# A change to a kernel

A Trainium2 kernel in raw Bass. Each change is traced through the code before it is run; then its result is given, and at the end why.

## The inputs

From the reference program:

~~~python
D_MODEL = 1024
BATCH = 1
SEQ = 512
DEPTH = 1
D_A = D_MODEL
CONV_A_WIDTH = 3
D_R = (D_MODEL * 5) // 4
N_RG_BLOCKS = 10
RG_BLOCK = D_R // N_RG_BLOCKS
CONV_R_WIDTH = 4
RG_C = 8.0
SPLITS = (D_A, 2 * D_A, 3 * D_A, 3 * D_A + D_R, 3 * D_A + 2 * D_R, 3 * D_A + 2 * D_R + D_MODEL)
D_IN = 3 * D_A + 2 * D_R + 2 * D_MODEL
N_EXPERTS = 16
N_GROUPS = 4
EXPERTS_PER_GROUP = N_EXPERTS // N_GROUPS
TOP_K = 2
D_FF_EXPERT = D_MODEL // 2
DN_ALPHA = (2.0 * DEPTH) ** 0.25
DN_BETA = (8.0 * DEPTH) ** -0.25
LN_EPS = 1e-5
kernel_name = 'hybrid_conv_rglru_grouped_moe_deepnorm'
_drawn_inputs = setup_inputs
def setup_inputs(seed: int = 0) -> dict:
    key = jax.random.key(seed)
    ks = jax.random.split(key, 24)
    def nrm(k, shape, scale):
        return jax.random.normal(k, shape, jnp.float32) * scale
    u = jax.random.uniform(ks[10], (DEPTH, D_R), jnp.float32, minval=0.9, maxval=0.999)
    p = u ** (1.0 / RG_C)
    rg_lambda = jnp.log(p) - jnp.log1p(-p)
    return {
        'x': nrm(ks[0], (BATCH, SEQ, D_MODEL), 1.0),
        'w_in': nrm(ks[1], (DEPTH, D_MODEL, D_IN), D_MODEL ** -0.5),
        'conv_a_w': nrm(ks[2], (DEPTH, CONV_A_WIDTH, D_A), CONV_A_WIDTH ** -0.5),
        'w_branch_a': nrm(ks[3], (DEPTH, D_A, D_MODEL), DN_BETA * D_A ** -0.5),
        'conv_r_w': nrm(ks[4], (DEPTH, CONV_R_WIDTH, D_R), CONV_R_WIDTH ** -0.5),
        'conv_r_b': nrm(ks[5], (DEPTH, D_R), 0.01),
        'w_rg_a': nrm(ks[6], (DEPTH, N_RG_BLOCKS, RG_BLOCK, RG_BLOCK), RG_BLOCK ** -0.5),
        'b_rg_a': nrm(ks[7], (DEPTH, N_RG_BLOCKS, RG_BLOCK), 0.01),
        'w_rg_x': nrm(ks[8], (DEPTH, N_RG_BLOCKS, RG_BLOCK, RG_BLOCK), RG_BLOCK ** -0.5),
        'b_rg_x': nrm(ks[9], (DEPTH, N_RG_BLOCKS, RG_BLOCK), 0.01),
        'rg_lambda': rg_lambda,
        'w_branch_r': nrm(ks[11], (DEPTH, D_R, D_MODEL), DN_BETA * D_R ** -0.5),
        'w_out': nrm(ks[12], (DEPTH, D_MODEL, D_MODEL), DN_BETA * D_MODEL ** -0.5),
        'ln1_g': 1.0 + nrm(ks[13], (DEPTH, D_MODEL), 0.02),
        'ln1_b': nrm(ks[14], (DEPTH, D_MODEL), 0.02),
        'w_router': nrm(ks[15], (D_MODEL, N_EXPERTS), D_MODEL ** -0.5),
        'b_router': nrm(ks[16], (N_EXPERTS,), 0.01),
        'w_exp_gate': nrm(ks[17], (DEPTH, N_EXPERTS, D_MODEL, D_FF_EXPERT), D_MODEL ** -0.5),
        'w_exp_up': nrm(ks[18], (DEPTH, N_EXPERTS, D_MODEL, D_FF_EXPERT), D_MODEL ** -0.5),
        'w_exp_down': nrm(ks[19], (DEPTH, N_EXPERTS, D_FF_EXPERT, D_MODEL), DN_BETA * D_FF_EXPERT ** -0.5),
        'ln2_g': 1.0 + nrm(ks[20], (DEPTH, D_MODEL), 0.02),
        'ln2_b': nrm(ks[21], (DEPTH, D_MODEL), 0.02),
    }
def setup_inputs(seed=0):
    import zlib
    import numpy as np
    out = dict(_drawn_inputs(seed))
    spreads = {}
    factors = {'b_rg_a': 84.043, 'b_rg_x': 32.393, 'ln2_g': 25.722, 'ln2_b': 23.947, 'conv_r_b': 2.717}
    for name, (base, spread) in spreads.items():
        noise = np.random.default_rng([zlib.crc32(name.encode()), seed]).standard_normal(out[name].shape)
        drawn = base * np.exp(spread * noise) if base else spread * noise
        out[name] = __import__('jax').numpy.asarray(drawn.astype(out[name].dtype))
    for name, factor in factors.items():
        out[name] = (out[name] * factor).astype(out[name].dtype)
    return out
~~~

## The kernel

This version passes the check below. Parts that the changes do not touch are left out, as marked.

~~~python
from contextlib import ExitStack
import concourse.bass as bass
from concourse import mybir
P = 128
F32 = mybir.dt.float32
F32R = mybir.dt.float32r
BF16 = mybir.dt.bfloat16
I32 = mybir.dt.int32
U32 = mybir.dt.uint32
ACT = mybir.ActivationFunctionType
ALU = mybir.AluOpType
AX = mybir.AxisListType.X
ds = bass.ds
# ... lines 14 to 19 left out
        self.eng, self.sem, self.n = eng, sem, 0
    def link(self, ins):
        ins.then_inc(self.sem, 1)
        self.n = self.n + 1
        self.eng.wait_ge(self.sem, self.n)
# ... lines 25 to 30 left out
def trunk_moe(nc, x, w_in, conv_a_w, w_branch_a, conv_r_w, conv_r_b, w_rg_a, b_rg_a, w_rg_x, b_rg_x,
              rg_lambda, w_branch_r, w_out, ln1_g, ln1_b, w_router, b_router,
              w_exp_gate, w_exp_up, w_exp_down, ln2_g, ln2_b, out):
    _, S, D = x.shape
    DR = conv_r_b.shape[1]
    NE, DF = w_exp_gate.shape[1], w_exp_gate.shape[3]
    GRP = 4
    NG = NE // GRP
    KD, KR, KF = D // P, DR // P, DF // P
    TT = S // P
    ALPHA = 2.0 ** 0.25
    BLOCKS = NE + (2 * S - 1) // (P + 1)
    ROWS = 2 * S
# ... lines 44 to 59 left out
    out2 = out.rearrange("a s d -> (a s) d")
    win_v = w_in[0].rearrange("(k p) n -> p k n", p=P)
# ... lines 62 to 70 stand in the diff
            return nc.alloc_sbuf_tensor_at(name, shape, dt, offset=base + int(kib * KIB))
        def sem(name):
            return ctx.enter_context(nc.semaphore(name))
# ... lines 74 to 82 left out
        zero = at("zero", 92, [P, D])
# ... lines 84 to 86 left out
        rows = at("rows", 102, [P, P])
# ... lines 88 to 100 left out
        x1 = at("x1", 186, [P, TT, D])
        ident = at("ident", 202, [P, P])
        before = at("before", 202.5, [P, P])
        ones = at("ones", 203, [P, P])
        chan = at("chan", 203.5, [P, P])
        wr = at("wr", 204, [P, KD, NE])
# ... lines 107 to 109 left out
        stat = at("stat", 206, [P, 48])
        dest = at("dest", 205.1875, [P, 2, TT], U32)
# ... lines 112 to 123 stand in the diff
        r4 = [at(f"r4_{i}", 159.5 + 0.0625 * i, [P, TT, NG]) for i in range(8)]
        r1 = [at(f"r1_{i}", 160 + 0.015625 * 2 * i, [P, TT]) for i in range(16)]
# ... lines 126 to 128 left out
        chosen = at("chosen", 155.75, [P, 2, TT, NE])
        rowsum = at("rowsum", 161.75, [P, 2, TT])
# ... lines 131 to 136 stand in the diff
        o_hi = [at(f"o_hi{h}", o, [P, KD, S], F32R) for h, o in enumerate([76, 106])]
        o_lo = [at(f"o_lo{h}", o, [P, KD, S], F32R) for h, o in enumerate([0, 122])]
        st1 = at("st1", 207, [P, TT, 20])
        est = [at(f"est{s}", o, [P, 4, DF]) for s, o in enumerate([16, 24, 32, 40, 106, 114])]
        ehi = [at(f"ehi{s}", o, [P, 4, DF], F32R) for s, o in enumerate([48, 64, 76, 0, 122, 170])]
        elo = [at(f"elo{s}", o, [P, 4, DF], F32R) for s, o in enumerate([56, 96, 84, 8, 130, 178])]
        xe = [at("xe0", 138, [P, D]), at("xe1", 92, [P, D])]
# ... lines 144 to 148 left out
        hb = at("hb", 152, [P, DF])
        hT_hi = at("hT_hi", 154, [P, KF, P], F32R)
        hT_lo = at("hT_lo", 156, [P, KF, P], F32R)
# ... lines 152 to 156 left out
        pairs = [ctx.enter_context(nc.psum_tensor(f"ps{n}", [P, 2, S], F32)) for n in "CDAB"]
        psC = pairs[0:2]
        psA, psB = ([pair[:, i, :] for i in range(2)] for pair in pairs[2:4])
# ... lines 160 to 167 left out
        masks = sem("masks")
# ... lines 169 to 222 left out
        folding = sem("folding")
        fold_t = sem("fold_t")
        x1_done = sem("x1_done")
        x1_t = sem("x1_t")
        x1T_done = sem("x1T_done")
        logit_done = sem("logit_done")
# ... lines 229 to 232 left out
        dest_done = sem("dest_done")
        plan_done = sem("plan_done")
# ... lines 235 to 241 stand in the diff
        pick_t = sem("pick_t")
        pick_done = sem("pick_done")
# ... lines 244 to 253 left out
        d_used = sem("d_used")
        xe_landed = [sem(f"xe_landed{p}") for p in range(2)]
# ... lines 256 to 267 left out
        y_evac = sem("y_evac")
# ... lines 269 to 276 left out
        C_CR = lambda k, j: 3 * KD + k * KR + j
# ... lines 278 to 283 left out
        def load_expert(sp, b, s, expert=None, again=False):
            if again or b > 0:
                if s < 4:
                    sp.wait_ge(gu_lo, b * 4 + (s - 3))
                else:
                    sp.wait_ge(d_lo, b * 2 + (s - 5))
            if expert is not None:
                sp.wait_ge(gu_lo, 4 * NE)
# ... lines 292 to 301 stand in the diff
            def load_x(t):
                sp.dma_start(x1[:, t, :], x2[t * P:(t + 1) * P, :]).then_inc(x_landed[t], 16)
            def load(N, p, src, K=KD):
                if not (isinstance(N, int) and N < 2):
                    sp.wait_ge(w_lo, N - 1)
                    sp.sem_inc(sp_step, 1)
                sp.dma_start(wst[p][:, 0:K, :], src).then_inc(w_landed[p], 16)
            def part(view, c0, j):
                if isinstance(j, int):
                    return view[:, :, c0 + j * P:c0 + (j + 1) * P]
                return view[:, :, ds(j * P + c0, P)]
# ... lines 313 to 326 left out
            for src, n in ((conv_a_w[0].rearrange("k (j c) -> (k j) c", c=P), 3 * KD),
# ... lines 328 to 333 left out
                sp.dma_start(rows[r:r + n, :], src).then_inc(rows_landed, 16)
# ... lines 335 to 372 left out
            for q, v in enumerate((ln1_g, ln1_b)):
                sp.dma_start(ln1_gb[q][:], v.to_broadcast([P, D])).then_inc(ln1_landed, 16)
            load_out(7)
            for s in (2, 3):
                load_expert(sp, 0, s)
            for s in range(2):
                load_expert(sp, 1, s)
# ... lines 380 to 398 stand in the diff
                for s in (4, 5):
                    load_expert(sp, b - 1, s, again=True)
            for s in (4, 5):
                load_expert(sp, NE - 1, s)
# ... lines 403 to 409 left out
            for n, v in enumerate((ln2_g, ln2_b)):
                sp.dma_start(ln2_gb[:, n, :], v.to_broadcast([P, D])).then_inc(ln2_landed, 16)
# ... lines 412 to 414 left out
            for t in range(TT):
                for n in range(2):
                    sp.dma_start(yg[:, n, t, :], ys[n * S + t * P:n * S + (t + 1) * P, :]).then_inc(got[t], 16)
# ... lines 418 to 422 left out
        def _(pool):
            nc.gpsimd.memset(ones[:], 1.0).then_inc(pool_step, 1)
            nc.gpsimd.memset(zero[:], 0.0).then_inc(pool_step, 1)
# ... lines 426 to 430 left out
            nc.gpsimd.affine_select(out=ident[:], in_=ones[:], compare_op=ALU.is_equal, fill=0.0,
                                    base=0, pattern=[[-1, P]], channel_multiplier=1).then_inc(masks, 1)
            nc.gpsimd.affine_select(out=before[:], in_=ones[:], compare_op=ALU.is_gt, fill=0.0,
                                    base=0, pattern=[[1, P]], channel_multiplier=-1).then_inc(masks, 1)
            pool.wait_ge(masks, 2)
# ... lines 436 to 460 stand in the diff
                                        in_=yb[b % 2][:], in_offset=None, bounds_check=ROWS - 1,
                                        oob_is_err=False).then_inc(y_stored[b % 2] if b < NE - 1 else more_stored, 16)
# ... lines 463 to 469 stand in the diff
                    pool.indirect_dma_start(
                        out=tab, out_offset=bass.IndirectOffsetOnAxis(ap=dest[:, n, t:t + 1], axis=0),
                        in_=pick[:, n, t, :], in_offset=None).then_inc(scat, 16)
# ... lines 473 to 486 stand in the diff
                with pool.Fori(0, more) as i:
                    pool.wait_ge(more_stored, i * 16 + 16)
                    pool.wait_ge(xe_t, i + NE)
                    pool.dma_start(cur[:], tab[ds(i * P + NE * P, P), :]).then_inc(cur_landed, 16)
                    pool.wait_ge(cur_landed, i * 16 + 16)
                    pool.sem_inc(pool_step, 1)
                    pool.indirect_dma_start(out=xe[0][:], out_offset=None, in_=x1d,
                                            in_offset=bass.IndirectOffsetOnAxis(ap=cur[:, 0:1].bitcast(U32), axis=0)
# ... lines 495 to 501 stand in the diff
        def _(pe):
            def x_back(t):
# ... lines 504 to 506 left out
                for k in range(KD):
                    mm = pe.transpose(psC[t % 2][:, k // 4, (k % 4) * P:(k % 4 + 1) * P],
                                      x1[:, t, k * P:(k + 1) * P], ident[:])
                mm.then_inc(xt_t, 1)
# ... lines 511 to 521 left out
            pe.wait_ge(masks, 1)
# ... lines 523 to 533 left out
            pe.transpose(psB[0][:, 0:NROW], rows[0:NROW, :], ident[0:NROW, 0:NROW]).then_inc(chan_t, 1)
            def product(bank, stat, moving, K, ready=None):
                (s_hi, s_lo), (m_hi, m_lo) = stat, moving
                for k in range(K):
# ... lines 538 to 541 left out
                    mm = pe.matmul(bank, s_lo[:, k, :], m_hi[:, k, :], start=False, stop=(k == K - 1))
# ... lines 543 to 550 left out
            def rg(j, p, first=False):
# ... lines 552 to 555 left out
                for n in range(2):
                    pe.matmul(psB[n], rg_hi[p][:, n, :], xc_hi[:], start=True, stop=False)
                    pe.matmul(psB[n], rg_hi[p][:, n, :], xc_lo[:], start=False, stop=False)
                    mm = pe.matmul(psB[n], rg_lo[p][:, n, :], xc_hi[:], start=False, stop=True)
                mm.then_inc(rg_done, 1)
# ... lines 561 to 583 left out
            for N0, bank, moving, read, K in (
# ... lines 585 to 587 left out
                    (N_GR, psB, (xT_hi, xT_lo), gr_read, KD),
                    (N_BR, psA, (hg_hi, hg_lo), mf_done, KR)):
                if N0 == N_GA:
                    pe.wait_ge(ya_done, KD)
# ... lines 592 to 602 stand in the diff
                n = KR if N0 == N_YR else KD
                for p in range(2):
                    tile(N0 + p, p, bank[p], moving, K, ready=u_l if N0 + p == N_BA else None)
                    if N0 + p == N_BA:
                        pe.wait_ge(u_done, KD)
                with pe.Fori(1, n // 2) as i:
# ... lines 609 to 615 stand in the diff
                for k in range(KD):
                    if t == 0:
                        if h == 0:
# ... lines 619 to 626 stand in the diff
                                   stop=(k == KD - 1))
                mm.then_inc(o_done, 1)
            def r_back(t, h):
                pe.wait_ge(r_done, h * TT + t + 1)
                for k in range(4 * h, 4 * h + 4):
                    mm = pe.transpose(out_ps[t][:, h, (k % 4) * P:(k % 4 + 1) * P],
                                      x1[:, t, k * P:(k + 1) * P], ident[:])
                return mm
            def rows_back(t):
                r_back(t, 0)
                r_back(t, 1).then_inc(x1_t, 1)
# ... lines 638 to 640 left out
            def router_part(t, ks):
                for k in ks:
                    mm = pe.matmul(logit_ps[t], x1T[:, t, k, :], wr[:, k, :],
                                   start=(k == 0), stop=(k == KD - 1))
                return mm
# ... lines 646 to 675 stand in the diff
                              start=(q == 0), stop=False)
                pe.matmul(psB[1][:, t * NE:(t + 1) * NE], before_b[:], sel[:, t, :], start=(t == 0), stop=True)
            for q in range(TT):
                mm = pe.matmul(psB[1][:, TT * NE:(TT + 1) * NE], ones_b[:], sel[:, q, :],
                               start=(q == 0), stop=(q == TT - 1))
            mm.then_inc(pos_done, 1)
            def rows_t(b, p, landed, count):
                pe.wait_ge(landed, count)
                if not (isinstance(b, int) and b == 0):
# ... lines 685 to 691 stand in the diff
                if not first:
                    pe.wait_ge(xe_l, b + 1)
                for s in parts:
# ... lines 695 to 699 left out
                    for k in range(4):
# ... lines 701 to 703 left out
                        mm = pe.matmul(psA[s // 2], x_lo[:, q, :], ehi[s][:, k, :], start=False,
                                       stop=(q == KD - 1))
                    mm.then_inc(gu_used, 1)
            def hidden_t(b, first=False):
                pe.wait_ge(h_done, b + 1)
# ... lines 709 to 727 stand in the diff
                    mm = pe.matmul(pick_ps[e][:, 0:2], chosen_by[:, e - 1, q, :], tokid[:, q, :],
                                   start=(q == 0), stop=(q == TT - 1))
                mm.then_inc(pick_t, 1)
            warm(6, psB[0])
            pe.wait_ge(x1_done, TT - 1)
            pe.wait_ge(x1_half, 1)
            for k in range(KD):
                if k == 4:
                    pe.wait_ge(x1_done, TT)
# ... lines 737 to 743 stand in the diff
                    pe.wait_ge(by_done, 1)
                    picks(1)
            mm.then_inc(xe_t, 1)
# ... lines 747 to 793 left out
        def _(act):
# ... lines 795 to 929 left out
            def e_round(b, s, first=False):
                act.wait_ge(e_landed[s], b * 16 + 16)
                if not first:
                    if s < 4:
                        act.wait_ge(gu_used, b * 4 + (s - 3))
                    else:
                        act.wait_ge(d_used, b * 2 + (s - 5))
                A(ehi[s][:], est[s][:], ACT.Copy).then_inc(gu_hi if s < 4 else d_hi, 1)
            act.wait_ge(mg_l, KD)
            def rT_copy(t, halves=(0, 1)):
                lo, n = 4 * halves[0], 4 * len(halves)
                A(x1T[:, t, lo:lo + n], out_ps[t][:, halves[0]:halves[-1] + 1, :].rearrange("p a (k c) -> p (a k) c", c=P),
                  ACT.Copy).then_inc(x1T_done, 1)
            def std(t):
                act.wait_ge(var_done, t + 1)
                A(st1[:, t, 15:16], st1[:, t, 14:15], ACT.Sqrt).then_inc(std_done, 1)
# ... lines 946 to 954 left out
            act.wait_ge(x1_t, 1)
# ... lines 956 to 958 left out
            act.wait_ge(x1_t, 2)
# ... lines 960 to 962 left out
            act.wait_ge(x1_t, 3)
            rT_copy(2)
            act.wait_ge(x1_t, 4)
            rT_copy(3, (0,))
            act.wait_ge(x1_t, 5)
            rT_copy(3, (1,))
            std(3)
            A(decay[:, 7, 0:1], ones[:, 0:1], ACT.Exp)
            act.wait_ge(lmax_done, 1)
# ... lines 972 to 977 stand in the diff
                    act.wait_ge(gu_used, b * 4)
                A(xe_hi[:], psC[0][:].rearrange("p a (k c) -> p (a k) c", c=P), ACT.Copy).then_inc(xe_h, 1)
            def rows_half(q):
                A(xe_hi[:, 4 * q:4 * q + 4], psC[0][:, q, :].rearrange("p (k c) -> p k c", c=P), ACT.Copy
# ... lines 982 to 987 left out
            def hidden_round(b, first=False):
                act.wait_ge(h_t, b + 1)
                if not first:
# ... lines 991 to 1003 stand in the diff
            rows_half(1)
            def turn(b):
                e_round(b + 1, 0)
                e_round(b + 1, 1)
                silu(b)
# ... lines 1009 to 1024 stand in the diff
            e_round(2, 0)
            e_round(2, 1)
            silu(1)
            act.wait_ge(xe_t, 3)
# ... lines 1029 to 1046 stand in the diff
            more = act.value_load(plan[0:1, 7:8], min_val=0, max_val=BLOCKS - NE)
            act.wait_ge(y_stored[0], NE // 2 * 16)
            with act.If(more > 0):
                with act.Fori(0, more) as i:
# ... lines 1051 to 1055 left out
                    for s in range(2):
                        e_round(b, 4 + s)
                    hidden_round(b)
# ... lines 1059 to 1065 stand in the diff
        def _(dve):
            V = nc.vector
            chain = Chain(dve, dve_step)
            def lo(N, p, K=KD):
                dve.wait_ge(w_hi, N + 1)
                V.tensor_tensor(wlo[p][:, 0:K, :], wst[p][:, 0:K, :], whi[p][:, 0:K, :],
                                ALU.subtract).then_inc(w_lo, 1)
            for t in range(TT):
                dve.wait_ge(xt_hi, t + 1)
                V.tensor_tensor(xT_lo[:, :, t * P:(t + 1) * P],
                                psC[t % 2][:].rearrange("p a (b c) -> p (a b) c", c=P),
                                xT_hi[:, :, t * P:(t + 1) * P], ALU.subtract).then_inc(xt_lo, 1)
# ... lines 1078 to 1080 left out
            V.tensor_copy(chan[:, 0:NROW], psB[0][:, 0:NROW]).then_inc(chan_ready, 1)
# ... lines 1082 to 1148 left out
            def gated_conv(i):
                for q in range(2):
# ... lines 1151 to 1169 left out
                    V.tensor_tensor(_tile(u_lo, j), tmp[3][:], _tile(u_hi, j), ALU.subtract).then_inc(u_l, 1)
# ... lines 1171 to 1181 left out
            dve.wait_ge(small_landed, 32)
            dve.wait_ge(masks, 3)
# ... lines 1184 to 1190 stand in the diff
                    chain.link(V.tensor_tensor_scan(_tile(zbuf, j), _tile(zbuf, j), _tile(ibuf, j), 0.0,
                                                    ALU.mult, ALU.add))
# ... lines 1193 to 1195 left out
                    V.scalar_tensor_tensor(tmp[1][:], tmp[5][:], 1.0 / GELU_A, yr[p][:],
                                           ALU.add, ALU.mult).then_inc(y_q, 1)
# ... lines 1198 to 1202 left out
            def hg_rest(j):
                dve.wait_ge(hg_h, j + 1)
                V.tensor_tensor(_tile(hg_lo, j), _tile(ibuf, j), _tile(hg_hi, j), ALU.subtract).then_inc(hg_l, 1)
# ... lines 1206 to 1220 left out
            dve.wait_ge(fold_t, 1)
# ... lines 1222 to 1230 left out
            for j in range(KD):
# ... lines 1232 to 1238 left out
                V.tensor_tensor(_tile(mg_lo, j), tmp[1][:], _tile(mg_hi, j), ALU.subtract).then_inc(mg_l, 1)
                if j in (4, 5, 6, 7):
                    o_rest(j - 4)
            def e_rest(b, s):
                if s < 4:
                    dve.wait_ge(gu_hi, b * 4 + (s + 1))
                else:
                    dve.wait_ge(d_hi, b * 2 + (s - 3))
                V.tensor_tensor(elo[s][:], est[s][:], ehi[s][:], ALU.subtract).then_inc(gu_lo if s < 4 else d_lo, 1)
            def residual(h, t):
                row = x1[:, t, h * S:(h + 1) * S]
                dve.wait_ge(o_done, h * TT + t + 1)
                V.scalar_tensor_tensor(row, row, ALPHA, out_ps[t][:, h, :], ALU.mult, ALU.add).then_inc(r_done, 1)
                dve.wait_ge(r_done, h * TT + t + 1)
                V.bn_stats(st1[:, t, 6 * h:6 * h + 6], row).then_inc(stats_done, 1)
            def norm(t):
                dve.wait_ge(stats_done, TT + t + 1)
                chain.link(V.bn_aggr(st1[:, t, 12:14], st1[:, t, 0:12].rearrange("p (a c) -> p a c", c=6)))
                V.tensor_scalar(st1[:, t, 14:15], st1[:, t, 13:14], LN_EPS, 0.25, ALU.add, ALU.mult).then_inc(var_done, 1)
# ... lines 1258 to 1263 left out
                chain.link(V.scalar_tensor_tensor(shift[:, t, :], folded[:, 0, :], st1[:, t, 19:20], folded[:, 1, :],
                                                  ALU.mult, ALU.subtract))
            def spread(t):
                dve.wait_ge(x1_t, t + 1)
                chain.link(V.scalar_tensor_tensor(x1[:, t, :], x1[:, t, :], st1[:, t, 12:13], ln1_gb[0][:],
                                                  ALU.subtract, ALU.mult))
# ... lines 1270 to 1281 stand in the diff
            def variance(u, n, count, eps=LN_EPS):
                dve.wait_ge(stats_done, count)
                for v in range(u, u + n):
                    ins = V.bn_aggr(stat[:, 24 + 2 * v:26 + 2 * v],
                                    stat[:, 12 * v:12 * v + 12].rearrange("p (a c) -> p a c", c=6))
                chain.link(ins)
                for v in range(u, u + n):
                    ins = V.tensor_scalar(stat[:, 28 + v:29 + v], stat[:, 25 + 2 * v:26 + 2 * v], eps, 0.25,
                                          ALU.add, ALU.mult)
                ins.then_inc(var_done, 1)
            def rstd(u, n, count):
                dve.wait_ge(std_done, count)
                chain.link(V.reciprocal(stat[:, 32 + u:32 + u + n], stat[:, 30 + u:30 + u + n]))
                for v in range(u, u + n):
                    ins = V.scalar_tensor_tensor(stat[:, 34 + v:35 + v], stat[:, 32 + v:33 + v],
# ... lines 1297 to 1300 left out
            def scale_rows(row, src, u, gb, done):
                chain.link(V.scalar_tensor_tensor(row, src, stat[:, 24 + 2 * u:25 + 2 * u], gb[:, 0, :],
                                                  ALU.subtract, ALU.mult))
                V.scalar_tensor_tensor(row, row, stat[:, 38 + u:39 + u], gb[:, 1, :],
                                       ALU.mult, ALU.add).then_inc(done, 1)
# ... lines 1306 to 1316 left out
            for t in range(TT):
                residual(1, t)
# ... lines 1319 to 1324 stand in the diff
                chain.link(V.tensor_tensor(o, a, b, op))
            def red(o, a, op):
                chain.link(V.tensor_reduce(o, a, AX, op))
            ex, iota3 = r16[1], iota_e[:].unsqueeze(1).to_broadcast([P, TT, NE])
            lb, inside = r16[2], r16[4]
            def beats(o, v):
                o = o[:].rearrange("p g (a b) -> p g a b", b=4)
                for d, mine, other in ((1, o[:, :, 0:3, 0], o[:, :, 0:3, 3]),
# ... lines 1333 to 1335 left out
                    ins = V.tensor_tensor(other, v[:, :, d:4], v[:, :, 0:4 - d], ALU.is_gt)
# ... lines 1337 to 1339 left out
            for t in range(TT):
                dve.wait_ge(logit_done, max(t + 1, TT - 1))
                ins = V.scalar_tensor_tensor(lb[:, t, :], logit_ps[t], st1[:, t, 18:19],
# ... lines 1343 to 1345 left out
            V.tensor_tensor(r16[0][:], lb[:], b16(r1[0][:]), ALU.subtract).then_inc(lmax_done, 1)
# ... lines 1347 to 1358 left out
            for e in range(3):
                ins = V.tensor_scalar(keys[:, e, :], sel[:, :, e], -1000.0, 1000.0, ALU.mult, ALU.add)
# ... lines 1361 to 1364 left out
            pos, row = r16[13], r16[14]
            at_pos = psB[1][:, 0:TT * NE].rearrange("p (t e) -> p t e", e=NE)
            def listed(e):
                dve.wait_ge(key_done, e + 1)
                for t in range(TT):
                    ins = V.tensor_scalar(chosen_by[:, e - 1, t, :], slots[:], keys[:, e, t:t + 1], None, ALU.is_equal)
                ins.then_inc(by_done, 1)
            def picked(e):
                dve.wait_ge(pick_t, e)
                V.tensor_scalar(pick0[:, e:e + 1], pick_ps[e][:, 0:1], pick_ps[e][:, 1:2],
                                None, ALU.add).then_inc(pick_done, 1)
            for e in range(3):
                V.tensor_tensor(keys[:, e, :], keys[:, e, :], at_pos[:, :, e], ALU.add).then_inc(key_done, 1)
            dve.wait_ge(key_done, 1)
            for t in range(TT):
                V.tensor_scalar(first_by[:, t, :], slots[:], keys[:, 0, t:t + 1], None, ALU.is_equal
# ... lines 1381 to 1387 stand in the diff
            for n in range(2, TT):
                chain.link(V.scalar_tensor_tensor(ext, cnt, float(n * P), ext, ALU.is_gt, ALU.add))
            chain.link(V.tensor_tensor_scan(inc, ones[:, 0:NE], ext, 0.0, ALU.mult, ALU.add))
            tt(bb, inc, ext, ALU.subtract)
# ... lines 1392 to 1397 stand in the diff
            chain.link(V.scalar_tensor_tensor(row[:], row[:], 1.0, sel[:], ALU.add, ALU.mult))
            V.tensor_reduce(rowsum[:, 0, :], row[:], AX, ALU.max)
# ... lines 1400 to 1413 stand in the diff
            tt(paid[0][:], r16[8][:], r16[3][:], ALU.mult)
            tt(paid[1][:], r16[8][:], paid[0][:], ALU.subtract)
            for n in range(2):
# ... lines 1417 to 1429 stand in the diff
                                ALU.subtract).then_inc(xe_l, 1)
            def hidden(b, first=False):
# ... lines 1432 to 1435 left out
                V.tensor_tensor(hb[:], sg[:], psA[1], ALU.mult).then_inc(h_done, 1)
            def hidden_rest(b):
                dve.wait_ge(h_h, b + 1)
                V.tensor_tensor(hT_lo[:], psC[1][:, 0, :].rearrange("p (k c) -> p k c", c=P), hT_hi[:],
                                ALU.subtract).then_inc(h_l, 1)
# ... lines 1441 to 1452 left out
            V.tensor_tensor(xe1_lo[:], psC[0][:].rearrange("p a (k c) -> p (a k) c", c=P), xe1_hi[:],
                            ALU.subtract).then_inc(xe_l, 1)
# ... lines 1455 to 1539 left out
~~~

## The check

Each version is built for the chip and then run in the instruction-level simulator with its race detector on. The run must end, and the outputs must be finite and agree with the reference within bounds. A version can fail by a data race, a semaphore race, a deadlock, NaN or inf, wrong values, a read of memory that it has not written, or a refusal by the build. The simulator fills memory that was never written with NaN and refuses most reads of bytes that still belong to an earlier tile. The race detector takes semaphore waits and drains, with what follows from them, as order. Queue order serves between TensorE's matmuls and transposes, except in the row-tile case below; on another engine it does not order a compute instruction's write after an earlier compute instruction's read, whatever the distance. It also counts as data races, when nothing orders them, two engines on one PSUM bank and 32-partition quadrant, reads included; two matmuls from different row tiles of one tiling mode into one bank and quadrant; and two Pool instructions in which different Q7 cores both read or both write the same 16 partitions, the cores being counted from each operand's start partition. A wait on an engine's compute instruction covers its earlier compute instructions. Most reads of SBUF or PSUM bytes last written under another tensor's name are refused, padding included.

## Change 1, to the kernel above

~~~diff
--- before.py
+++ after.py
@@ -62,9 +62,9 @@
     wba_v = w_branch_a[0].rearrange("(k p) n -> p k n", p=P)
     wbr_v = w_branch_r[0].rearrange("(k p) n -> p k n", p=P)
     wout_v = w_out[0].rearrange("(k p) n -> p k n", p=P)
-    x1d = nc.dram_tensor("x1d", (ROWS + P, D), F32, kind="Internal").ap()
+    x1d = nc.dram_tensor("x1d", (S + P, D), F32, kind="Internal").ap()
     ys = nc.dram_tensor("ys", (ROWS + P, D), F32, kind="Internal").ap()
-    tab = nc.dram_tensor("tab", (BLOCKS * P, 2), I32, kind="Internal").ap()
+    tab = nc.dram_tensor("tab", (BLOCKS * P, 3), I32, kind="Internal").ap()
     with ExitStack() as ctx:
         base = (nc.sbuf_base + 31) // 32 * 32
         def at(name, kib, shape, dt=F32):
@@ -112,12 +112,12 @@
         ones_b = at("ones_b", 205.5, [P, P], BF16)
         before_b = at("before_b", 205.75, [P, P], BF16)
         slots = at("slots", 206.25, [P, P], BF16)
-        pick = at("pick", 206.5, [P, 2, TT, 2], I32)
-        lists = at("lists", 206.625, [P, BLOCKS, 2], I32)
-        vacant = at("vacant", 102.5, [P, P, 2], I32)
+        pick = at("pick", 206.5, [P, 2, TT, 3], I32)
+        lists = at("lists", 206.625, [P, BLOCKS, 3], I32)
+        vacant = at("vacant", 102.5, [P, P, 3], I32)
         plan = at("plan", 205.25, [P, 8], I32)
         pick0 = at("pick0", 204.84375, [P, 4], U32)
-        cur = at("cur", 205.28125, [P, 2], I32)
+        cur = at("cur", 205.28125, [P, 3], I32)
         keys = at("keys", 205.3125, [P, 3, TT])
         tokid = at("tokid", 205.375, [P, TT, 2], BF16)
         r16 = [at(f"r16_{i}", 154 + 0.25 * i, [P, TT, NE]) for i in range(20)]
@@ -131,6 +131,7 @@
         x1T = at("x1T", 170, [P, TT, KD, P])
         ln1_gb = [at("ln1_g", 92, [P, D]), at("ln1_b", 72, [P, D])]
         wr_b = at("wr_b", 202.5, [P, KD, NE])
+        wr_sum = at("wr_sum", 207.6875, [P, 2, NE])
         folded = at("folded", 207.3125, [P, 2, NE])
         shift = at("shift", 207.4375, [P, TT, NE])
         o_st = [at(f"o_st{p}", 174 + 4 * p, [P, 2, S]) for p in range(3)]
@@ -235,7 +236,6 @@
         trash_zeroed = sem("trash_zeroed")
         tab_cleared = sem("tab_cleared")
         x1_stored = sem("x1_stored")
-        x1_again = sem("x1_again")
         key_done = sem("key_done")
         first_done = sem("first_done")
         by_done = sem("by_done")
@@ -292,10 +292,11 @@
             e = b if expert is None else expert
             w = (w_exp_gate, w_exp_up, w_exp_down)[s // 2]
             w = w[0, e] if isinstance(e, int) else w[0, ds(e, 1)].rearrange("a k n -> (a k) n")
+            rows = w.rearrange("(p k) n -> p k n", p=P)
             if s < 4:
-                src = w.rearrange("(k p) n -> p k n", p=P)[:, 4 * (s % 2):4 * (s % 2) + 4, :]
+                src = rows[:, 4 * (s % 2):4 * (s % 2) + 4, :]
             else:
-                src = w.rearrange("(k p) n -> p k n", p=P)[:, :, (s - 4) * DF:(s - 3) * DF]
+                src = rows[:, 2 * (s - 4):2 * (s - 4) + 2, :].rearrange("p k (a n) -> p (k a) n", n=DF)
             sp.dma_start(est[s][:], src).then_inc(e_landed[s], 16)
         @block.sync
         def _(sp):
@@ -380,19 +381,15 @@
             for t in range(TT - 1):
                 sp.wait_ge(x1_done, t + 1)
                 sp.dma_start(x1d[t * P:(t + 1) * P, :], x1[:, t, :]).then_inc(x1_stored, 16)
+            load_expert(sp, 1, 2)
             sp.wait_ge(o_done, HALVES * TT)
             for s in (4, 5):
                 load_expert(sp, 0, s)
+            load_expert(sp, 1, 3)
             sp.wait_ge(x1_done, TT)
             sp.dma_start(x1d[S - P:S, :], x1[:, TT - 1, :]).then_inc(x1_stored, 16)
-            for s in range(2, 4):
-                load_expert(sp, 1, s)
-            for t in range(TT):
-                sp.dma_start(x1d[S + t * P:S + (t + 1) * P, :], x1[:, t, :]).then_inc(x1_again, 16)
             for s in range(4, 6):
                 load_expert(sp, 1, s)
-            for s in range(4):
-                load_expert(sp, 2, s)
             with sp.Fori(3, NE) as b:
                 for s in range(4):
                     load_expert(sp, b, s, again=True)
@@ -436,25 +433,27 @@
             nc.gpsimd.tensor_copy(before_b[:], before[:]).then_inc(masks, 1)
             nc.gpsimd.tensor_copy(ones_b[:], ones[:]).then_inc(masks, 1)
             for n in range(2):
-                nc.gpsimd.iota(pick[:, n, :, 0], pattern=[[P, TT]], base=n * S,
-                               channel_multiplier=1).then_inc(masks, 1)
+                for q in range(2):
+                    nc.gpsimd.iota(pick[:, n, :, q], pattern=[[P, TT]], base=n * q * S,
+                                   channel_multiplier=1).then_inc(masks, 1)
             nc.gpsimd.iota(tokid[:, :, 0], pattern=[[0, TT]], base=0, channel_multiplier=1,
                            allow_small_or_imprecise_dtypes=True).then_inc(masks, 1)
             nc.gpsimd.iota(tokid[:, :, 1], pattern=[[P, TT]], base=0, channel_multiplier=0,
                            allow_small_or_imprecise_dtypes=True).then_inc(masks, 1)
-            nc.gpsimd.iota(vacant[:, :, 0], pattern=[[1, P]], base=ROWS,
-                           channel_multiplier=0).then_inc(masks, 1)
-            nc.gpsimd.memset(vacant[:, :, 1], 0).then_inc(masks, 1)
-            pool.wait_ge(masks, 10)
+            for q, row in enumerate((S, ROWS)):
+                nc.gpsimd.iota(vacant[:, :, q], pattern=[[1, P]], base=row,
+                               channel_multiplier=0).then_inc(masks, 1)
+            nc.gpsimd.memset(vacant[:, :, 2], 0).then_inc(masks, 1)
+            pool.wait_ge(masks, 13)
             pool.wait_ge(tile_done, 20)
             pool.dma_start(tab.rearrange("(b p) w -> b p w", p=P), vacant[0:BLOCKS]).then_inc(tab_cleared, 16)
-            pool.dma_start(x1d[ROWS:ROWS + P, :], zero[:]).then_inc(trash_zeroed, 16)
+            pool.dma_start(x1d[S:S + P, :], zero[:]).then_inc(trash_zeroed, 16)
             pool.wait_ge(tab_cleared, 16)
             pool.wait_ge(trash_zeroed, 16)
-            def gather(b, idx, n=ROWS):
-                pool.indirect_dma_start(out=xe[b % 2][:], out_offset=None, in_=x1d[0:n, :],
+            def gather(b, idx):
+                pool.indirect_dma_start(out=xe[b % 2][:], out_offset=None, in_=x1d,
                                         in_offset=bass.IndirectOffsetOnAxis(ap=idx, axis=0),
-                                        bounds_check=n - 1, oob_is_err=False).then_inc(xe_landed[b % 2], 16)
+                                        bounds_check=S - 1, oob_is_err=False).then_inc(xe_landed[b % 2], 16)
             def scatter(b, idx):
                 pool.wait_ge(y_evac, b * 2 + 2)
                 pool.indirect_dma_start(out=ys, out_offset=bass.IndirectOffsetOnAxis(ap=idx, axis=0),
@@ -463,7 +462,7 @@
             pool.wait_ge(x1_stored, 16 * TT)
             for e in (1, 2):
                 pool.wait_ge(pick_done, e)
-                gather(e, pick0[:, e:e + 1], S)
+                gather(e, pick0[:, e:e + 1])
             pool.wait_ge(dest_done, 1)
             for n in range(2):
                 for t in range(TT):
@@ -473,14 +472,13 @@
             pool.wait_ge(scat, 16 * 2 * TT)
             pool.dma_start(lists[:], tab.rearrange("(b p) w -> p b w", p=P)).then_inc(lists_landed, 16)
             pool.wait_ge(lists_landed, 16)
-            pool.wait_ge(x1_again, 16 * TT)
             for b in range(3, NE):
                 pool.wait_ge(xe_t, b - 1)
                 gather(b, lists[:, b, 0:1].bitcast(U32))
                 if b >= 4:
-                    scatter(b - 4, lists[:, b - 4, 0:1].bitcast(U32))
+                    scatter(b - 4, lists[:, b - 4, 1:2].bitcast(U32))
             for b in range(NE - 4, NE):
-                scatter(b, lists[:, b, 0:1].bitcast(U32))
+                scatter(b, lists[:, b, 1:2].bitcast(U32))
             pool.wait_ge(plan_done, 2)
             more = pool.value_load(plan[0:1, 7:8], min_val=0, max_val=BLOCKS - NE)
             with pool.If(more > 0):
@@ -495,7 +493,7 @@
                                             ).then_inc(more_landed, 16)
                     pool.wait_ge(y_evac, i * 2 + (2 * NE + 2))
                     pool.sem_inc(pool_step, 1)
-                    pool.indirect_dma_start(out=ys, out_offset=bass.IndirectOffsetOnAxis(ap=cur[:, 0:1].bitcast(U32),
+                    pool.indirect_dma_start(out=ys, out_offset=bass.IndirectOffsetOnAxis(ap=cur[:, 1:2].bitcast(U32),
                                                                                          axis=0),
                                             in_=yb[0][:], in_offset=None).then_inc(more_stored, 16)
         @block.tensor
@@ -592,11 +590,8 @@
                 if N0 == N_GR:
                     pe.wait_ge(hg_done, KR)
                     pe.wait_ge(folding, 1)
-                    for n in range(2):
-                        for k in range(KD):
-                            mm = pe.matmul(psC[0][:, 0, n * NE:(n + 1) * NE], ones[:], (wr, wr_b)[n][:, k, :],
-                                           start=(k == 0), stop=(k == KD - 1))
-                    mm.then_inc(fold_t, 1)
+                    pe.matmul(psC[0][:, 0, 0:2 * NE], ones[:], wr_sum[:].rearrange("p a e -> p (a e)"),
+                              start=True, stop=True).then_inc(fold_t, 1)
                 if N0 == N_BR:
                     pe.wait_ge(ga_read, KD)
                     pe.wait_ge(hg_l, KR)
@@ -609,7 +604,7 @@
                     for p in range(2):
                         pe.wait_ge(read, 2 * i + (p - 1))
                         tile(2 * i + (N0 + p), p, bank[p], moving, K)
-            def out_tile(h, t, between=None):
+            def out_tile(h, t, between={}):
                 if t == TT - 1:
                     pe.wait_ge(mf_done, KD)
                 cols = slice(t * P, (t + 1) * P)
@@ -619,8 +614,8 @@
                             pe.wait_ge(mg_l, k + 1)
                         if k % 2 == 0:
                             pe.wait_ge(o_l, h * KD // 2 + k // 2 + 1)
-                    if between is not None and k == KD // 2:
-                        between()
+                    for step in between.get(k, ()):
+                        step()
                     pe.matmul(out_ps[t][:, h, :], mg_hi[:, k, cols], o_hi[h][:, k, :], start=(k == 0), stop=False)
                     pe.matmul(out_ps[t][:, h, :], mg_lo[:, k, cols], o_hi[h][:, k, :], start=False, stop=False)
                     mm = pe.matmul(out_ps[t][:, h, :], mg_hi[:, k, cols], o_lo[h][:, k, :], start=False,
@@ -646,30 +641,30 @@
             def router(t):
                 pe.wait_ge(x1T_done, t + 1)
                 router_part(t, range(KD)).then_inc(logit_done, 1)
-            def between_2():
-                rows_back(1)
-                router(0)
-            def between_3():
-                rows_back(2)
-                r_back(3, 0).then_inc(x1_t, 1)
+            def back_first(t):
+                r_back(t, 0).then_inc(x1_t, 1)
+            def router_start(t):
+                pe.wait_ge(x1T_done, t + 1)
+                router_part(t, range(0, 4))
+            def router_end(t):
+                router_part(t, range(4, KD)).then_inc(logit_done, 1)
             pe.wait_ge(gr_read, KD)
             for t in range(TT):
                 out_tile(0, t)
             out_tile(1, 0)
-            out_tile(1, 1, lambda: rows_back(0))
-            out_tile(1, 2, between_2)
-            out_tile(1, 3, between_3)
-            router(1)
-            router(2)
+            out_tile(1, 1, {4: [lambda: rows_back(0)]})
+            out_tile(1, 2, {4: [lambda: rows_back(1)], 6: [lambda: router(0)]})
+            out_tile(1, 3, {3: [lambda: rows_back(2), lambda: back_first(3)], 5: [lambda: router(1)],
+                            7: [lambda: router_start(2)]})
+            router_end(2)
             r_back(3, 1).then_inc(x1_t, 1)
-            pe.wait_ge(x1T_done, TT)
-            router_part(3, range(0, 4))
+            router_start(3)
             pe.wait_ge(x1T_done, TT + 1)
-            router_part(3, range(4, KD)).then_inc(logit_done, 1)
+            router_end(3)
             pe.wait_ge(gu_hi, 1)
             warm(14, psC[1][:, 1, :])
             pe.wait_ge(sel_done, 1)
-            pe.wait_ge(masks, 8)
+            pe.wait_ge(masks, 10)
             for t in range(TT):
                 for q in range(t):
                     pe.matmul(psB[1][:, t * NE:(t + 1) * NE], ones_b[:], sel[:, q, :],
@@ -685,7 +680,7 @@
                     pe.wait_ge(xe_l, b)
                 for k in range(KD):
                     mm = pe.transpose(psC[0][:, k // 4, (k % 4) * P:(k % 4 + 1) * P],
-                                      xe[p][:, k * P:(k + 1) * P], ident[:])
+                                      xe[p][:].rearrange("p (c k) -> p k c", k=KD)[:, k, :], ident[:])
                 mm.then_inc(xe_t, 1)
             def gate_up(b, first=False, parts=range(4), rows=None):
                 x_hi, x_lo = rows or (xe_hi, xe_lo)
@@ -709,19 +704,23 @@
                 if not first:
                     pe.wait_ge(h_l, b)
                 for k in range(KF):
-                    mm = pe.transpose(psC[1][:, 0, k * P:(k + 1) * P], hb[:, k * P:(k + 1) * P], ident[:])
+                    mm = pe.transpose(psC[1][:, 0, k * P:(k + 1) * P],
+                                  hb[:].rearrange("p (c k) -> p k c", k=KF)[:, k, :], ident[:])
                 mm.then_inc(h_t, 1)
             def down(b, first=False):
                 pe.wait_ge(h_l, b + 1)
+                if not first:
+                    pe.wait_ge(y_evac, b * 2)
                 for s in range(2):
-                    if not first:
-                        pe.wait_ge(y_evac, b * 2 + (s - 1))
                     pe.wait_ge(d_lo, b * 2 + (s + 1))
-                    for k in range(KF):
-                        pe.matmul(psB[s], hT_hi[:, k, :], ehi[4 + s][:, k, :], start=(k == 0), stop=False)
-                        pe.matmul(psB[s], hT_hi[:, k, :], elo[4 + s][:, k, :], start=False, stop=False)
-                        mm = pe.matmul(psB[s], hT_lo[:, k, :], ehi[4 + s][:, k, :], start=False,
-                                       stop=(k == KF - 1))
+                    for q in range(2):
+                        k = 2 * s + q
+                        for n in range(2):
+                            at_k = 2 * q + n
+                            pe.matmul(psB[n], hT_hi[:, k, :], ehi[4 + s][:, at_k, :], start=(k == 0), stop=False)
+                            pe.matmul(psB[n], hT_hi[:, k, :], elo[4 + s][:, at_k, :], start=False, stop=False)
+                            mm = pe.matmul(psB[n], hT_lo[:, k, :], ehi[4 + s][:, at_k, :], start=False,
+                                           stop=(k == KF - 1))
                     mm.then_inc(d_used, 1)
             def picks(e):
                 for q in range(TT):
@@ -737,7 +736,8 @@
                 for t in range(TT):
                     if k == 0:
                         pe.wait_ge(first_done, t + 1)
-                    mm = pe.matmul(psC[0][:, k // 4, (k % 4) * P:(k % 4 + 1) * P], x1[:, t, k * P:(k + 1) * P],
+                    mm = pe.matmul(psC[0][:, k // 4, (k % 4) * P:(k % 4 + 1) * P],
+                                   x1[:, t, :].rearrange("p (c k) -> p k c", k=KD)[:, k, :],
                                    first_by[:, t, :], start=(t == 0), stop=(t == TT - 1))
                 if k == 3:
                     mm.then_inc(x0_t, 1)
@@ -972,6 +972,7 @@
             A(r16[1][:], r16[0][:], ACT.Exp).then_inc(exp_done, 1)
             act.wait_ge(o_done, HALVES * TT)
             e_round(0, 4, first=True)
+            e_round(0, 5, first=True)
             def rows_round(b, first=False):
                 act.wait_ge(xe_t, b + 1)
                 if not first:
@@ -991,13 +992,13 @@
                     act.wait_ge(d_used, b * 2)
                 A(hT_hi[:], psC[1][:, 0, :].rearrange("p (k c) -> p k c", c=P), ACT.Copy).then_inc(h_h, 1)
             def y_out(b, s):
-                act.wait_ge(d_used, b * 2 + (s + 1))
+                act.wait_ge(d_used, b * 2 + 2)
                 if b < 2:
                     act.wait_ge(lists_landed, 16)
                 else:
                     act.wait_ge(y_stored[b % 2], b // 2 * 16)
                 A(yb[b % 2][:, s * DF:(s + 1) * DF], psB[s], ACT.Copy,
-                  scale=lists[:, b, 1:2].bitcast(F32)).then_inc(y_evac, 1)
+                  scale=lists[:, b, 2:3].bitcast(F32)).then_inc(y_evac, 1)
             act.wait_ge(x0_t, 1)
             rows_half(0)
             act.wait_ge(xe_t, 1)
@@ -1009,16 +1010,16 @@
                 rows_round(b + 1)
                 e_round(b + 1, 2)
                 e_round(b + 1, 3)
+                e_round(b, 4)
+                e_round(b, 5)
+                hidden_round(b)
                 for s in range(2):
-                    e_round(b, 4 + s)
                     y_out(b - 1, s)
-                hidden_round(b)
             e_round(1, 0)
             e_round(1, 1)
             act.wait_ge(xe_t, 2)
             A(xe1_hi[:], psC[0][:].rearrange("p a (k c) -> p (a k) c", c=P), ACT.Copy).then_inc(xe_h, 1)
             silu(0, first=True)
-            e_round(0, 5, first=True)
             e_round(1, 2)
             e_round(1, 3)
             hidden_round(0, first=True)
@@ -1029,18 +1030,19 @@
             A(xe_hi[:], psC[0][:].rearrange("p a (k c) -> p (a k) c", c=P), ACT.Copy).then_inc(xe_h, 1)
             e_round(2, 2)
             e_round(2, 3)
+            e_round(1, 4)
+            e_round(1, 5)
+            hidden_round(1)
             for s in range(2):
-                e_round(1, 4 + s)
                 y_out(0, s)
-            hidden_round(1)
             for b in range(2, NE - 1):
                 turn(b)
             silu(NE - 1)
             e_round(NE - 1, 4)
-            y_out(NE - 2, 0)
+            e_round(NE - 1, 5)
             hidden_round(NE - 1)
-            e_round(NE - 1, 5)
-            y_out(NE - 2, 1)
+            for s in range(2):
+                y_out(NE - 2, s)
             for s in range(2):
                 y_out(NE - 1, s)
             act.wait_ge(plan_done, 2)
@@ -1059,7 +1061,7 @@
                     act.wait_ge(d_used, b * 2 + 2)
                     act.wait_ge(more_stored, i * 16 + 16)
                     A(yb[0][:], pairs[3][:].rearrange("p a s -> p (a s)"), ACT.Copy,
-                      scale=lists[:, ds(b, 1), 1].bitcast(F32)).then_inc(y_evac, 2)
+                      scale=lists[:, ds(b, 1), 2].bitcast(F32)).then_inc(y_evac, 2)
             for t in range(TT):
                 _std(act, TT + t, var_done, std_done, stat, t % 2, 1)
         @block.vector
@@ -1184,7 +1186,9 @@
             for v, c0 in ((wr_b, C_BN), (wr, C_G)):
                 chain.link(V.tensor_tensor(v[:], wr[:],
                                            chan[:, c0:c0 + KD].unsqueeze(2).to_broadcast([P, KD, NE]), ALU.mult))
-            dve.sem_inc(folding, 1)
+            for n, v in enumerate((wr, wr_b)):
+                ins = V.tensor_reduce(wr_sum[:, n, :], v[:].rearrange("p k e -> p e k"), AX, ALU.add)
+            ins.then_inc(folding, 1)
             def gelu_r(i):
                 for p in range(2):
                     j = 2 * i + p
@@ -1270,12 +1274,12 @@
                 V.scalar_tensor_tensor(x1[:, t, :], x1[:, t, :], st1[:, t, 18:19], ln1_gb[1][:],
                                        ALU.mult, ALU.add).then_inc(x1_done, 1)
             def spread_half(t, h, done):
-                cols = slice(h * S, (h + 1) * S)
+                def part(v):
+                    return v.rearrange("p (c k) -> p c k", k=KD)[:, :, 4 * h:4 * h + 4]
+                row, g, b = part(x1[:, t, :]), part(ln1_gb[0][:]), part(ln1_gb[1][:])
                 dve.wait_ge(x1_t, 5)
-                chain.link(V.scalar_tensor_tensor(x1[:, t, cols], x1[:, t, cols], st1[:, t, 12:13], ln1_gb[0][:, cols],
-                                                  ALU.subtract, ALU.mult))
-                V.scalar_tensor_tensor(x1[:, t, cols], x1[:, t, cols], st1[:, t, 18:19], ln1_gb[1][:, cols],
-                                       ALU.mult, ALU.add).then_inc(done, 1)
+                chain.link(V.scalar_tensor_tensor(row, row, st1[:, t, 12:13], g, ALU.subtract, ALU.mult))
+                V.scalar_tensor_tensor(row, row, st1[:, t, 18:19], b, ALU.mult, ALU.add).then_inc(done, 1)
             def moments(halves, u):
                 for h, half in enumerate(halves):
                     V.bn_stats(stat[:, 12 * u + 6 * h:12 * u + 6 * h + 6], half).then_inc(stats_done, 1)
@@ -1319,6 +1323,8 @@
                 norm(t)
                 if t < TT - 1:
                     spread(t)
+                if t in (1, 2):
+                    e_rest(0, t + 1)
             def b16(v):
                 return v.unsqueeze(2).to_broadcast([P, TT, NE])
             def tt(o, a, b, op):
@@ -1381,7 +1387,6 @@
                                 ).then_inc(first_done, 1)
             spread_half(TT - 1, 1, x1_done)
             listed(1)
-            listed(2)
             V.tensor_copy(pos[:], at_pos)
             chain.link(V.tensor_copy(cnt, psB[1][:, TT * NE:(TT + 1) * NE]))
             chain.link(V.tensor_scalar(ext, cnt, float(P), None, ALU.is_gt))
@@ -1392,6 +1397,7 @@
             tt(bb, bb, iota_e[:], ALU.subtract)
             V.tensor_scalar(row[:], pos[:], float(P), None, ALU.is_ge)
             chain.link(V.tensor_scalar(bb, bb, float(P), float((NE - 1) * P), ALU.mult, ALU.add))
+            picked(1)
             tt(row[:], row[:], bb.unsqueeze(1).to_broadcast([P, TT, NE]), ALU.mult)
             tt(row[:], row[:], pos[:], ALU.add)
             chain.link(V.scalar_tensor_tensor(row[:], iota3, float(P), row[:], ALU.mult, ALU.add))
@@ -1400,14 +1406,13 @@
             red(r1[1][:], row[:], ALU.add)
             chain.link(V.tensor_tensor(rowsum[:, 1, :], r1[1][:], rowsum[:, 0, :], ALU.subtract))
             chain.link(V.tensor_scalar(dest[:], rowsum[:], -1.0, None, ALU.add))
-            picked(1)
             def rows_half(q):
                 dve.wait_ge((x0_h, xe_h)[q], 1)
                 V.tensor_tensor(xe_lo[:, 4 * q:4 * q + 4], psC[0][:, q, :].rearrange("p (k c) -> p k c", c=P),
                                 xe_hi[:, 4 * q:4 * q + 4], ALU.subtract).then_inc((x0_l, xe_l)[q], 1)
             rows_half(0)
+            listed(2)
             rows_half(1)
-            picked(2)
             paid = [r16[6], r16[7]]
             tt(r16[8][:], ex[:], sel[:], ALU.mult)
             tt(r16[3][:], row[:], b16(rowsum[:, 0, :]), ALU.is_equal)
@@ -1417,13 +1422,12 @@
                 V.tensor_reduce(r1[5 + n][:], paid[n][:], AX, ALU.add)
             red(r1[7][:], r16[8][:], ALU.add)
             chain.link(V.reciprocal(r1[8][:], r1[7][:]))
-            dve.wait_ge(masks, 6)
+            dve.wait_ge(masks, 8)
             for n in range(2):
-                ins = V.scalar_tensor_tensor(pick[:, n, :, 1].bitcast(F32), r1[5 + n][:], 1.0 / ALPHA, r1[8][:],
+                ins = V.scalar_tensor_tensor(pick[:, n, :, 2].bitcast(F32), r1[5 + n][:], 1.0 / ALPHA, r1[8][:],
                                              ALU.mult, ALU.mult)
             ins.then_inc(dest_done, 1)
-            e_rest(0, 2)
-            e_rest(0, 3)
+            picked(2)
             def rows_rest(b):
                 dve.wait_ge(xe_h, b + 1)
                 V.tensor_tensor(xe_lo[:], psC[0][:].rearrange("p a (k c) -> p (a k) c", c=P), xe_hi[:],
~~~

### Trace

1. Hunks in order:
- `x1d` shrinks to S+P rows; `tab` grows to 3 words.
- `pick`, `lists`, `vacant`, `cur` grow to 3 words; `wr_sum` is new at 207.6875.
- `x1_again` goes.
- `load_expert`: rows become "(p k)", and the down slots split by k.
- SP: loads (1,2) and (1,3) move earlier; the `x1_again` stores and the loop of `load_expert(sp, 2, s)` go.
- Pool: more iotas, `masks` to 13, gather index column 0, scatter index column 1.
- PE: fold matmul, `between` dictionary, router order, strided transposes, `down` order.
- ACT: `e_round(0, 5)` earlier, `y_out` after `hidden_round`, scale column 2.
- DVE: reduces into `wr_sum`, `spread_half` interleaved, `e_rest(0, 2)` and `(0, 3)` earlier, `listed(2)`, `picked(1)` and `picked(2)` moved.

2. Space. BLOCKS = 16 + 1023//129 = 23. `pick` is 96 bytes, 206.5 to 206.594, below `lists` at 206.625. `lists` is 276 bytes, ending at 206.895, below `st1` at 207. `cur` is 12 bytes, ending below `keys`. `st1` (320 bytes) ends at 207.3125, `folded` (128) at 207.4375, `shift` (256) at 207.6875, and `wr_sum` (128) at 207.8125 KiB = 212800 bytes above `base`. The Trainium skill's SBUF page gives about 208 KiB usable, 212992 bytes, so 192 remain for `base`. The value of `nc.sbuf_base` is not printed. `vacant` now ends at 104; tenants of 103.5 to 104 at that time are in lines left out.

3. `masks`. Old count: 2 selects, 2 copies, 2 picks, 2 tokid, 1 vacant iota, 1 memset = 10. New: 2+2+4+2+2+1 = 13, matching `pool.wait_ge(masks, 13)`. The picks end at 8, which DVE waits for; tokid ends at 10, which PE waits for. Closed.

4. Table columns. The pick base is `n * q * S`: column 0 is the token row for both n, column 1 adds 512 for n=1. Vacant rows are S+j and ROWS+j. `gather` skips S+j through `bounds_check=S - 1`, leaving old finite rows of `xe`, as both buffers were filled from `pick0` first. The tail loop reads x1d[S:S+P], zeroed by `pool.dma_start(x1d[S:S + P, :], zero[:])`. Column 2 holds the weight in `pick`, `y_out` and the tail. Removing `x1_again` leaves gathers covered by `x1_stored` at 64. Closed.

5. Fold. The reduces follow linked writes of `wr_b` and `wr`; the second increments `folding`, which covers the first. ones^T times the sum over k equals the old sum of eight matmuls, and order (wr, wr_b) is kept. Closed.

6. Permutation. Gate and up row is p*8+k; the transpose takes column c*8+k. `hb` takes c*4+k against down rows p*4+k. For s=5, q=1, n=0: k=3, `at_k`=2, which is row 1 of that slot's pair, columns 0 to 511. Correct. `spread_half(…, 0)` writes c*8+0..3, exactly what k<4 reads while half 1 is still being written; the bytes are disjoint. Closed.

7. `down` opens two groups, in psB[0] and psB[1]: separate banks. It waits `y_evac` 2b, produced by `y_out(b-1, 1)` in `turn(b)` after `hidden_round(b)`, which needs only `h_t` b+1 and `d_used` 2b. There is no cycle in those lines. `e_round(0, 5)` writes 170 to 178, over `x1T`; ACT has passed `lmax_done`, which follows all four logits. Closed.

8. Early `e_rest(0, 2)` waits `gu_hi` 3. The place of `e_round(0, 2)` in ACT is in lines left out (946 to 962), so that stays unresolved. `elo[2]` at 84 to 92 lies over `o_hi[0]`, whose readers finished by `o_done` 4, and DVE has passed `o_done` 6. `picked(1)` waits `pick_t` 1, reachable from `by_done` 1. The PSUM home of `pick_ps` is left out.

9. SP loads, by hand, for slot 0. Before: experts 0 and 1, then `for s in range(4): load_expert(sp, 2, s)`, then `with sp.Fori(3, NE) as b`. After: expert 0, expert 1, then straight to `with sp.Fori(3, NE) as b`. Was the expert-2 loop moved elsewhere in the diff? The added SP lines are only `load_expert(sp, 1, 2)` and `load_expert(sp, 1, 3)`. The loop's first index is still 3. Inside it, `load_expert(sp, b, s, again=True)` covers s 0 to 3 for b, and (4, 5) for b-1. So expert 2's down slots are loaded at b=3, but its gate and up slots never. Lines left out are the same in both versions, so they cannot hold a replacement unless the old program loaded them twice.

10. Semaphores at that point. `e_landed[0]` has had two loads: 32. ACT runs `e_round(2, 0)`, whose first line is `act.wait_ge(e_landed[s], b * 16 + 16)`, so it needs 48. The only next load into slot 0 is b=3, s=0, which first executes `sp.wait_ge(gu_lo, b * 4 + (s - 3))` = 9. `gu_lo` counts `e_rest` on slots 0 to 3: blocks 0 and 1 give 8. The ninth is `e_rest(2, 0)`, which waits `gu_hi` 2*4+1 = 9. The ninth `gu_hi` increment comes from `e_round(2, 0)` itself.

11. Cycle: ACT waits for SP's load, SP waits for DVE's `gu_lo` 9, DVE waits for ACT's `gu_hi` 9. Could an earlier increment fill `gu_lo`? The old load of (2, 0) waited 8-3 = 5, which is `e_rest(1, 0)`, so the numbering agrees with one increment per slot and block. Nothing on Pool or PE increments `e_landed` or `gu_lo` in the printed lines. Had SP passed, block 2 would have used expert 3's weights anyway.

12. Weighing. Steps 8 and 2 leave possibilities that rest on unseen lines. The cycle of step 11 is met on every schedule, after block 1's gate and up weights are split, before any output is complete. The forecast is a deadlock with ACT at `e_landed[0]` ≥ 48, SP at `gu_lo` ≥ 9 and DVE at `gu_hi` ≥ 9.

Verdict before the run: it deadlocks (chance of passing: 3 in 100).

### Result

The version deadlocked.

~~~text
DeadlockException: Deadlock detected!
simulate(): machine quiescent with 7 timeline(s) still parked — deadlock:
  Core 0: SP waits for DVE, DVE waits for ACT, ACT waits for SP.
  The program has branches, so an instruction said to be still to come may never run.
  Core 0: SP is stuck at I-5634 (FusedRegOps, just before kernel.py:300): gu_lo (Sem198) is 8 and must be >= 9. DVE I-5384 (TensorTensor, kernel.py:1251) would add 1, but DVE is stuck at it; 11 more instructions would add to it.
  Core 0: DVE is stuck at I-5384 (TensorTensor, kernel.py:1251): gu_hi (Sem197) is 8 and must be >= 9. ACT I-3927 (Activation, kernel.py:937) would add 1, but comes 1 instruction after I-3926, where ACT is stuck; 59 more instructions would add to it.
  Core 0: ACT is stuck at I-3926 (EventSemaphore, just before kernel.py:937): e_landed0 (Sem191) is 32 and must be >= 48. SP I-553 (DMACopy, kernel.py:300) would add 16, but comes 1 instruction after I-5634, where SP is stuck; 1 more instruction would add to it.
  Core 0: PL is stuck at I-766 (RegisterMove, just before kernel.py:459): y_evac (Sem217) is 0 and must be >= 2. ACT I-3953 (Activation, kernel.py:1000) would add 1, but comes 18 instructions after I-3926, where ACT is stuck; 32 more instructions would add to it.
  Core 0: PE is stuck at I-2662 (EventSemaphore, just before kernel.py:707): h_done (Sem213) is 1 and must be >= 2. DVE I-5390 (TensorTensor, kernel.py:1440) would add 1, but comes 3 instructions after I-5384, where DVE is stuck; 3 more instructions would add to it.
~~~

## Trying a fix

Steps 9 to 11 found it: SP at `gu_lo` 8 of 9, DVE at `gu_hi` 8 of 9, ACT at `e_landed0` 32 of 48. The repair must supply expert 2's four gate and up loads; here they go before the loop, after `load_expert(sp, 1, s)`.

~~~diff
--- before.py
+++ after.py
@@ -391,4 +391,6 @@
             for s in range(4, 6):
                 load_expert(sp, 1, s)
+            for s in range(4):
+                load_expert(sp, 2, s)
             with sp.Fori(3, NE) as b:
                 for s in range(4):
~~~

The restored loads wait for `gu_lo` 5 to 8, all reached in the stuck state, and raise slots 0 to 3 to 48, so ACT's ninth `gu_hi` and DVE's ninth `gu_lo` follow. Each slot then gets one load per block. The down slots already have theirs. No space changes. The risk is a second fault behind block 2: the later `y_out` or the tail loop. The printed waits show none. Chance of passing: 85 in 100.

The patched version passed the check.

The run confirms that the program now ends with correct outputs and no race reported; the patched version was not run on a chip. The patch cures the fault: expert 2's gate and up weights are loaded again, at their old place, and only that deletion is taken back. Starting the loop at 2 and dropping the explicit (1, 4) and (1, 5) loads would issue the same loads in another order, with expert 2's gate and up loads ahead of (1, 4) and (1, 5); that form was not run. No hunk was tested alone.

## Why change 1 failed

The deciding rule comes from the code: each engine's stream runs in order, so a wait never passes when every increment that could still satisfy it lies behind the waits of the same circle. Before the change the deleted loop protected these lines: its load into slot 0 waited only for `e_rest(1, 0)`, which needs nothing of expert 2. A chip would hang as well; the Trainium skill's page on debugging hangs names unsatisfiable semaphore waits as a usual cause.

The trace in hindsight. The forecast was right. Steps 9 to 11 decided it, and the message bore them out. Step 8 left the place of `e_round(0, 2)` and the home of `pick_ps` open, and step 2 left `nc.sbuf_base` and the old tenants under the longer `vacant` open, as the lines and the value that decide them are not printed. The pass of the patched version, which keeps those parts of the change, settles them for the simulator. Step 11's remark that block 2 would have used expert 3's weights was not run.

To carry over. When prefetches ahead of a rolled loop are moved or deleted, list for each slot every block index loaded, up to the loop's first index, and compare the count with what the consumer's wait requires.
